# A change to a kernel

A Trainium2 kernel in Tile for eight cores. Each change is traced through the code before it is run; then its result is given, and at the end why.

## The inputs

From the reference program:

~~~python
D_MODEL = 1024
BATCH = 1
SEQ = 256
DEPTH = 2
D_MIX = 2 * D_MODEL
D_SSD = D_MIX // 2
SSD_HEAD_DIM = 64
SSD_HEADS = D_SSD // SSD_HEAD_DIM
SSD_GROUPS = 2
SSD_HEADS_PER_GROUP = SSD_HEADS // SSD_GROUPS
SSD_STATE = 128
SSD_CHUNK = 128
CONV_WIDTH = 4
D_CONV = D_SSD + 2 * SSD_GROUPS * SSD_STATE
D_SGU = D_MIX - D_SSD
SGU_HEAD_DIM = 128
SGU_HEADS = D_SGU // SGU_HEAD_DIM
SGU_CHUNK = 128
D_IN_PROJ = D_SSD + D_CONV + SSD_HEADS + 2 * D_SGU
D_FF = 3584
N_EXPERTS = 8
TOP_K = 2
N_DENSE = (DEPTH + 1) // 2
N_MOE = DEPTH // 2
EPS = 1e-6
kernel_name = 'hymba_style_ssd_gmlp_moe_trunk'
_drawn_inputs = setup_float32
def setup_float32(seed: int = 0) -> dict:
    key = jax.random.key(0)
    ks = jax.random.split(key, 24)
    f32 = jnp.float32
    def nrm(k, shape, scale):
        return jax.random.normal(k, shape, f32) * scale
    def gain(k, shape):
        return 1.0 + 0.02 * jax.random.normal(k, shape, f32)
    dt0 = jnp.exp(jax.random.uniform(ks[5], (DEPTH, SSD_HEADS), f32, np.log(1e-3), np.log(1e-1)))
    dt_bias = dt0 + jnp.log(-jnp.expm1(-dt0))
    a_log = jnp.log(jax.random.uniform(ks[6], (DEPTH, SSD_HEADS), f32, 1.0, 16.0))
    return {
        'x': jax.random.normal(ks[0], (BATCH, SEQ, D_MODEL), f32),
        'norm_mix_g': gain(ks[1], (DEPTH, D_MODEL)),
        'w_in': nrm(ks[2], (DEPTH, D_MODEL, D_IN_PROJ), D_MODEL ** -0.5),
        'conv_w': nrm(ks[3], (DEPTH, CONV_WIDTH, D_CONV), CONV_WIDTH ** -0.5),
        'conv_b': nrm(ks[4], (DEPTH, D_CONV), 0.02),
        'dt_bias': dt_bias,
        'a_log': a_log,
        'd_skip': gain(ks[7], (DEPTH, SSD_HEADS)),
        'ssd_norm_g': gain(ks[8], (DEPTH, D_SSD)),
        'sgu_norm_g': gain(ks[9], (DEPTH, D_SGU)),
        'sgu_norm_b': nrm(ks[10], (DEPTH, D_SGU), 0.02),
        'w_spatial': nrm(ks[11], (DEPTH, SGU_HEADS, SGU_CHUNK, SGU_CHUNK), SGU_CHUNK ** -0.5),
        'b_spatial': gain(ks[12], (DEPTH, SGU_HEADS, SGU_CHUNK)),
        'sgu_out_g': gain(ks[13], (DEPTH, D_SGU)),
        'w_out': nrm(ks[14], (DEPTH, D_MIX, D_MODEL), D_MIX ** -0.5),
        'norm_ffn_g': gain(ks[15], (DEPTH, D_MODEL)),
        'ffn_w_gate': nrm(ks[16], (N_DENSE, D_MODEL, D_FF), D_MODEL ** -0.5),
        'ffn_w_up': nrm(ks[17], (N_DENSE, D_MODEL, D_FF), D_MODEL ** -0.5),
        'ffn_w_down': nrm(ks[18], (N_DENSE, D_FF, D_MODEL), D_FF ** -0.5),
        'moe_w_router': nrm(ks[19], (N_MOE, D_MODEL, N_EXPERTS), D_MODEL ** -0.5),
        'moe_w_gate': nrm(ks[20], (N_MOE, N_EXPERTS, D_MODEL, D_FF), D_MODEL ** -0.5),
        'moe_w_up': nrm(ks[21], (N_MOE, N_EXPERTS, D_MODEL, D_FF), D_MODEL ** -0.5),
        'moe_w_down': nrm(ks[22], (N_MOE, N_EXPERTS, D_FF, D_MODEL), D_FF ** -0.5),
        'final_norm_g': gain(ks[23], (D_MODEL,)),
    }
def setup_float32(seed=0):
    import zlib
    import numpy as np
    out = dict(_drawn_inputs(seed))
    spreads = {}
    factors = {'d_skip': 2.914, 'sgu_norm_g': 4.143, 'sgu_norm_b': 2.927, 'final_norm_g': 2.905}
    for name, (base, spread) in spreads.items():
        noise = np.random.default_rng([zlib.crc32(name.encode()), seed]).standard_normal(out[name].shape)
        drawn = base * np.exp(spread * noise) if base else spread * noise
        out[name] = __import__('jax').numpy.asarray(drawn.astype(out[name].dtype))
    for name, factor in factors.items():
        out[name] = (out[name] * factor).astype(out[name].dtype)
    return out
def setup_inputs():
    return {k: jnp.asarray(v).astype(jnp.bfloat16) for k, v in setup_float32(0).items()}
~~~

## The kernel

This version passes the check below.

~~~python
from concourse import mybir
import concourse.bass as bass
from concourse.masks import make_identity
AX = ("core_a", "core_b", "hbm")
G = [list(range(8))]
bf = mybir.dt.bfloat16
f32 = mybir.dt.float32
i32 = mybir.dt.int32
ALU = mybir.AluOpType
ACT = mybir.ActivationFunctionType
X = mybir.AxisListType.X
EPS = 1e-6
DEPTH_DMA = 4
def input_shard_spec():
    v = (None, AX)
    return {
        "norm_ffn_g": v, "dt_bias": v, "a_log": v, "d_skip": v, "ssd_norm_g": v,
        "sgu_norm_g": v, "sgu_norm_b": v, "sgu_out_g": v,
        "w_spatial": (None, AX, None, None), "b_spatial": (None, AX, None),
        "ffn_w_gate": (None, None, AX), "ffn_w_up": (None, None, AX), "ffn_w_down": (None, AX, None),
        "moe_w_router": (None, AX, None),
        "moe_w_gate": (None, None, None, AX), "moe_w_up": (None, None, None, AX),
        "moe_w_down": (None, None, AX, None),
        "final_norm_g": (AX,),
    }
def kernel(tc, ins, outs):
    nc = tc.nc
    V, S, PE, PL = nc.vector, nc.scalar, nc.tensor, nc.gpsimd
    out = outs[0]
    with (
        tc.sbuf_pool(name="const", bufs=1) as cp,
        tc.sbuf_pool(name="wp", bufs=1) as wp,
        tc.sbuf_pool(name="wk", bufs=1) as wk,
        tc.sbuf_pool(name="sm", bufs=2) as sm,
    ):
        pid = nc.sync.partition_id()
        pida = nc.scalar.partition_id()
        pidv = nc.vector.partition_id()
        SYNC = mybir.DependencyInfo(mybir.DependencyClass.Sync, mybir.DependencyReason.DATA)
        hist = []
        def wload(o, i):
            d = nc.sync.dma_start(out=o, in_=i)
            depth = 8 if len(hist) < 20 else DEPTH_DMA
            if len(hist) >= depth:
                tc.add_manual_dep(d.ins, hist[-depth].ins.name, SYNC, reason="throttle")
            hist.append(d)
            return d
        idb = cp.tile([128, 128], bf, name="idb")
        make_identity(nc, idb[:])
        idf = cp.tile([128, 128], f32, name="idf")
        make_identity(nc, idf[:])
        LT = cp.tile([128, 128], f32, name="LT")
        PL.memset(LT[:], 1.0)
        PL.affine_select(LT[:], LT[:], [[1, 128]], ALU.is_ge, 0.0, base=0, channel_multiplier=-1)
        MN = cp.tile([128, 128], f32, name="MN")
        PL.memset(MN[:], 0.0)
        PL.affine_select(MN[:], MN[:], [[1, 128]], ALU.is_ge, -1e30, base=0, channel_multiplier=-1)
        epsc = cp.tile([128, 1], f32, name="epsc")
        V.memset(epsc[:], EPS)
        dum = cp.tile([128, 1], f32, name="dum")
        ltb = cp.tile([128, 128], bf, name="ltb")
        PL.memset(ltb[:], 1.0)
        PL.affine_select(ltb[:], ltb[:], [[1, 128]], ALU.is_gt, 0.0, base=0, channel_multiplier=-1)
        iota9 = cp.tile([128, 9], f32, name="iota9")
        PL.iota(iota9[:], [[1, 9]], base=0, channel_multiplier=0, allow_small_or_imprecise_dtypes=True)
        iot = cp.tile([128, 512], mybir.dt.float16, name="iot")
        PL.iota(iot[:], [[1, 512]], base=0, channel_multiplier=0, allow_small_or_imprecise_dtypes=True)
        def tabload():
            S.add_instruction(mybir.InstLoadActFuncSet(name=nc.get_next_instruction_name(), ins=[], outs=[], act_func_set_id=6))
        ms = tc.manual_schedule(engines={mybir.EngineType.PE, mybir.EngineType.Activation, mybir.EngineType.DVE})
        ms.__enter__()
        xt = wk.tile([128, 8, 130], f32, name="xt", tag="pay8", bufs=2)[:].rearrange("p a b -> p (a b)")[:, 0:1024].bitcast(bf).rearrange("p (c d) -> p c d", c=2)
        xr = ins["x"][0].rearrange("(c p) d -> p c d", p=128)
        for c in range(2):
            wload(xt[:, c], xr[:, c])
        xs = wk.tile([128, 2, 128], bf, name="xs")
        g0r = cp.tile([16, 128], bf, name="g0r")
        prc = cp.tile([96, 128], bf, name="prc")
        prb = cp.tile([24, 128], bf, name="prb")
        prow = cp.tile([64, 128], bf, name="prow")
        V.memset(prow[:], 0.0)
        S.dma_start(out=g0r[:], in_=ins["norm_mix_g"].rearrange("l (k p) -> (l k) p", p=128))
        S.dma_start(out=prc[:], in_=ins["conv_w"].rearrange("l k (c p) -> (l k c) p", p=128))
        S.dma_start(out=prb[:], in_=ins["conv_b"].rearrange("l (c p) -> (l c) p", p=128))
        tabload()
        ss0 = sm.tile([128, 2], f32, name="ss0")
        junk = wk.tile([128, 1024], bf, name="junk", bufs=1)
        for c in range(2):
            S.activation(junk[:], xt[:, c], ACT.Square, accum_out=ss0[:, c:c + 1])
        bcs = cp.tile([128, 12], bf, name="bcs")
        for i, n in enumerate(("dt_bias", "a_log", "d_skip")):
            PL.dma_start(out=bcs[:, 4 * i:4 * i + 4], in_=ins[n].rearrange("a b -> (a b)").partition_broadcast(128))
        S.dma_start(out=xs[:], in_=xr[:, :, bass.ds(pida * 128, 128)])
        for r, n in ((38, "ssd_norm_g"), (40, "sgu_norm_g"), (42, "sgu_norm_b"), (44, "sgu_out_g"), (46, "norm_ffn_g")):
            PL.dma_start(out=prow[r:r + 2], in_=ins[n][:, :])
        PL.dma_start(out=prow[49:50], in_=ins["final_norm_g"].rearrange("(a b) -> a b", a=1))
        bsB = cp.tile([128, 2, 128], bf, name="bsB")
        PL.dma_start(out=bsB[:], in_=ins["b_spatial"].rearrange("l h i -> (l h i)").partition_broadcast(128).rearrange("p (l i) -> p l i", l=2))
        wsr = cp.tile([128, 2, 128], bf, name="wsr")
        PL.dma_start(out=wsr[:], in_=ins["w_spatial"].rearrange("l h i j -> i (l h) j"))
        wrt = cp.tile([128, 8], bf, name="wrt")
        PL.dma_start(out=wrt[:], in_=ins["moe_w_router"][0])
        win, wout, gu, guf, dn = [], [], [], [], []
        goff = (pid // 4) * 128
        def load_mixer(l):
            w = wp.tile([128, 8, 770], bf, name=f"win{l}", tag="win", bufs=2)
            wi = ins["w_in"][l].rearrange("(k p) f -> p k f", p=128)
            for dst, n, off in ((640, 128, pid * 128 + 3600), (768, 2, pid * 2 + 2560), (512, 128, pid * 128 + 2576), (0, 128, pid * 128 + 1024),
                                (128, 128, goff + 2048), (256, 128, goff + 2304),
                                (384, 128, pid * 128)):
                for kk in ((0, 8),) if n == 2 else ((0, 4), (4, 8)):
                    wload(w[:, kk[0]:kk[1], dst:dst + n], wi[:, kk[0]:kk[1], bass.ds(off, n)])
            win.append(w)
        def load_wout(l):
            w = wp.tile([128, 2, 1024], bf, name=f"wout{l}", tag="wout", bufs=2)
            for i in range(2):
                wload(w[:, i, :], ins["w_out"][l][bass.ds(pid * 128 + 1024 * i, 128), :])
            wout.append(w)
        NG, ND = 4, 3
        gub = [wp.tile([128, 7232], bf, name=f"gub{i}") for i in range(NG)]
        dnb = [wp.tile([128, 4, 1024], bf, name=f"dnb{i}") for i in range(ND)]
        for t in gub:
            V.memset(t[:, 7168:7232], 0.0)
        for t in dnb:
            V.memset(t[64:128, 3], 0.0)
        gsrc = [(ins["ffn_w_gate"][0], ins["ffn_w_up"][0])] + [(ins["moe_w_gate"][0, e], ins["moe_w_up"][0, e]) for e in range(8)]
        dsrc = [ins["ffn_w_down"][0]] + [ins["moe_w_down"][0, e] for e in range(8)]
        def load_gu():
            if len(gu) > 8:
                return
            tf = gub[len(gu) % NG]
            t = tf[:, 0:7168].rearrange("p (k f) -> p k f", k=8)
            for h, src in zip((0, 448), gsrc[len(gu)]):
                r = src.rearrange("(k p) f -> p k f", p=128)
                for kk in range(0, 8, 2):
                    wload(t[:, kk:kk + 2, h:h + 448], r[:, kk:kk + 2, :])
            gu.append(t)
            guf.append(tf)
        def load_dn():
            if len(dn) > 8:
                return
            t, d_ = dnb[len(dn) % ND], dsrc[len(dn)]
            for k in range(3):
                wload(t[:, k], d_[k * 128:k * 128 + 128, :])
            wload(t[0:64, 3], d_[384:448, :])
            dn.append(t)
        load_mixer(0)
        load_wout(0)
        load_gu()
        load_dn()
        load_mixer(1)
        load_wout(1)
        for _ in range(ND - 1):
            load_gu()
            load_dn()
        while len(gu) < NG:
            load_gu()
        oneb = cp.tile([128, 256], bf, name="oneb")
        V.memset(oneb[:], 1.0)
        def newton(v, n, name):
            sh = sm.tile([128, n], i32, name="rsi")
            y = sm.tile([128, n], f32, name="rsy" + name)
            a = sm.tile([128, n], f32, name="rsa")
            def steps():
                V.tensor_scalar(sh[:], v.bitcast(i32), 1, None, op0=ALU.logical_shift_right)
                yield
                V.tensor_scalar(y[:].bitcast(i32), sh[:], -1, 0x5F3759DF, op0=ALU.mult, op1=ALU.add)
                yield
                for _ in range(2):
                    V.tensor_mul(a[:], y[:], y[:])
                    yield
                    V.scalar_tensor_tensor(a[:], a[:], -0.5, v, op0=ALU.mult, op1=ALU.mult)
                    yield
                    V.scalar_tensor_tensor(y[:], a[:], 1.5, y[:], op0=ALU.add, op1=ALU.mult)
                    yield
            return y, steps()
        def rs_act(src, shape, scale, name, pool=None):
            t = (pool or sm).tile(shape, f32, name="rln" + name)
            S.activation(t[:], src, ACT.Ln, scale=scale, bias=epsc[:])
            o = (pool or sm).tile(shape, f32, name="rex" + name)
            S.activation(o[:], t[:], ACT.Exp, scale=-0.5)
            return o
        def table(f):
            if f == ACT.Ln:
                tabload()
            else:
                S.activation(dum[:], epsc[:], f)
        from contextlib import contextmanager
        @contextmanager
        def exchange(*outs):
            with tc.collective(replica_groups=G, shared_outs=[o if isinstance(o, bass.AP) else o[:] for o in outs], sems=len(outs)) as cc:
                left = list(zip(outs, cc.sems))
                def send(src, ag):
                    dst, r = left.pop(0)
                    d_ = dst if isinstance(dst, bass.AP) else dst[:]
                    s_ = src if isinstance(src, bass.AP) else src[:]
                    if ag:
                        cc.remote_dma_broadcast_einops(d_, s_, remote_sem=r, repeat="R p f -> S p R f")
                    else:
                        cc.remote_dma_broadcast_einops(d_, s_, remote_sem=r, rearrange="R p S f -> S p R f")
                    return lambda: cc.wait_inc(r, 16, acquire=[d_])
                yield send
        pp_cm = tc.psum_pool(name="pp", bufs=8)
        pp = pp_cm.__enter__()
        def bank(dt=f32, n=512):
            return pp.tile([128, n], dt, name="ps", tag="ps")
        pb = bank(bf, 1024)
        PE.transpose(pb[:, 0:16], g0r[:], idb[0:16, 0:16])
        g0c = cp.tile([128, 16], f32, name="g0c")
        V.tensor_copy(g0c[:], pb[:, 0:16])
        hT = wk.tile([128, 8, 146], f32, name="hT0", tag="hT", bufs=2)[:].rearrange("p a b -> p (a b)")[:, 0:1024].bitcast(bf).rearrange("p (k t) -> p k t", k=8)
        for c in range(2):
            pxs = [bank(bf, 1024) for _ in range(2)]
            for k in range(8):
                PE.transpose(pxs[k // 4][:, (k % 4) * 128:(k % 4) * 128 + 128], xt[:, c, k * 128:k * 128 + 128], idb[:])
            for h in range(2):
                V.tensor_tensor(hT[:, 4 * h:4 * h + 4, c * 128:c * 128 + 128], pxs[h][:, 0:512].rearrange("p (k t) -> p k t", k=4),
                                g0c[:, 4 * h:4 * h + 4].unsqueeze(2).to_broadcast([128, 4, 128]), op=ALU.mult)
        bcf = cp.tile([128, 12], f32, name="bcf")
        V.tensor_copy(bcf[:], bcs[:])
        pc = cp.tile([128, 64], f32, name="pc")
        pch = cp.tile([128, 64], f32, name="pch")
        dcol = cp.tile([128, 2], f32, name="dcol")
        dg = cp.tile([128, 32, 128], bf, name="dg")
        hres = wk.tile([128, 256], f32, name="hres0", tag="hres", bufs=2)
        wsT = cp.tile([128, 2, 128], bf, name="wsT")
        RR = cp.tile([128, 2, 128], f32, name="R")
        def params0():
            S.activation(bcf[:, 4:8], bcs[:, 4:8], ACT.Exp)
            V.tensor_scalar_mul(bcf[:, 4:8], bcf[:, 4:8], -1.0)
        def params1():
            pb = bank(bf, 1024)
            PE.transpose(pb[:, 0:64], prow[:], idb[0:64, 0:64])
            PE.transpose(pb[:, 64:160], prc[:], idb[0:96, 0:96])
            PE.transpose(pb[:, 160:184], prb[:], idb[0:24, 0:24])
            V.tensor_copy(pc[:], pb[:, 0:64])
            pcv = cp.tile([128, 10, 12], f32, name="pcv")
            V.tensor_copy(pcv[:].rearrange("p a c -> p (a c)"), pb[:, 64:184])
            for i, o in enumerate((pidv, pidv // 4 + 8, pidv // 4 + 10)):
                V.tensor_copy(pc[:, 8 + 8 * i:16 + 8 * i].unsqueeze(2), pcv[:, 0:8, bass.ds(o, 1)])
                V.tensor_copy(pc[:, 32 + 2 * i:34 + 2 * i].unsqueeze(2), pcv[:, 8:10, bass.ds(o, 1)])
            V.tensor_copy(pc[:, 48:49], g0c[:, bass.ds(pidv + 8, 1)])
            dsr = bcf[:, 8:12].rearrange("p (l h) -> p h l", h=2)
            V.tensor_scalar_mul(dcol[0:64], dsr[0:64, 0], 0.5)
            V.tensor_scalar_mul(dcol[64:128], dsr[64:128, 1], 0.5)
            V.tensor_scalar_mul(pch[:], pc[:], 0.5)
        def diags(l, step=lambda: None):
            for i in range(3):
                step()
                for k in range(4):
                    V.tensor_scalar_mul(dg[:, l * 16 + i * 5 + k], idb[:], pc[:, 8 + i * 8 + l * 4 + k:9 + i * 8 + l * 4 + k])
                step()
                V.tensor_scalar_mul(dg[:, l * 16 + i * 5 + 4], idb[:], pc[:, 32 + 2 * i + l:33 + 2 * i + l])
            V.tensor_scalar_mul(dg[:, l * 16 + 15], idb[:], dcol[:, l:l + 1])
        def params2():
            px = bank(bf, 1024)
            for c in range(2):
                PE.transpose(px[:, c * 128:c * 128 + 128], xs[:, c], idb[:])
            S.copy(hres[:], px[:, 0:256])
            pw = bank(bf, 1024)
            for l in range(2):
                PE.transpose(pw[:, l * 128:l * 128 + 128], wsr[:, l], idb[:])
                V.tensor_mul(wsT[:, l], pw[:, l * 128:l * 128 + 128], LT[:])
            pr = bank()
            for l in range(2):
                PE.matmul(pr[:, l * 128:l * 128 + 128], lhsT=oneb[:, 0:128], rhs=wsT[:, l], start=True, stop=True)
                V.scalar_tensor_tensor(RR[:, l], pr[:, l * 128:l * 128 + 128], pc[:, 42 + l:43 + l], bsB[:, l], op0=ALU.mult, op1=ALU.add)
        def gains(l):
            V.tensor_scalar_mul(wout[l][:, 0], wout[l][:, 0], pch[:, 38 + l:39 + l])
            V.tensor_scalar_mul(wout[l][:, 1], wout[l][:, 1], pc[:, 44 + l:45 + l])
        def rows(cols, n, p=None, off=0):
            p = p or bank()
            for j in range(n):
                PE.matmul(p[:, off + j * 128:off + j * 128 + 128], lhsT=cols[:, j:j + 1].to_broadcast([128, 128]), rhs=idf[:], start=True, stop=True)
            return p
        def mixer(l, hT, ssum, hres):
            w = win[l]
            z0 = wk.tile([128, 8, 130], f32, name="z0", tag="z8", bufs=2)
            z1 = wk.tile([128, 8, 130], f32, name="z1", tag="z8", bufs=2)
            vsa = wk.tile([128, 8, 4], f32, name="vsa")
            hTn = wk.tile([128, 1168], f32, name="hTg", tag="hT", bufs=2)[:, 0:1168 if l else 1040].rearrange("p (r f) -> p r f", r=8)
            with exchange(vsa, z0, z1, hTn) as send:
                return mixer_body(l, hT, ssum, hres, w, z0, z1, vsa, hTn, send)
        def mixer_body(l, hT, ssum, hres, w, z0, z1, vsa, hTn, send):
            T = lambda shape, dt, name, bufs=1: wk.tile(shape, dt, name=name, bufs=bufs)
            rs = rs_act(ssum, [128, 2], 1.0 / 1024, "c")
            if l == 0:
                params0()
            pv = bank()
            for c in range(2):
                for k in range(8):
                    PE.matmul(pv[:, c * 256:c * 256 + 130], lhsT=hT[:, k, c * 128:c * 128 + 128], rhs=w[:, k, 640:770], start=k == 0, stop=k == 7)
            if l == 0:
                params1()
            rp = rows(rs, 2)
            rB = T([128, 256], f32, "rB")
            V.tensor_copy(rB[:], rp[:, 0:256])
            if l == 0:
                diags(0)
            def proj(off):
                p = bank()
                for k in range(8):
                    PE.matmul(p[:, 0:256], lhsT=w[:, k, off:off + 128], rhs=hT[:, k, 0:256], start=k == 0, stop=k == 7)
                return p
            dtp = T([128, 4], f32, "dtp")
            for c in range(2):
                V.scalar_tensor_tensor(dtp[:, 2 * c:2 * c + 2], pv[:, c * 256 + 128:c * 256 + 130], rs[:, c:c + 1], bcf[:, 2 * l:2 * l + 2], op0=ALU.mult, op1=ALU.add)
            ab = sm.tile([128, 4], f32, name="ab")
            V.scalar_tensor_tensor(ab[:], dtp[:], -1.0, dtp[:], op0=ALU.mult, op1=ALU.max)
            S.activation(ab[:], ab[:], ACT.Exp, scale=-1.0)
            S.activation(ab[:], ab[:], ACT.Ln, bias=1.0)
            vg = T([128, 2, 128], f32, "vg")
            vst = T([128, 4], f32, "vst")
            for c in range(2):
                S.activation(vg[:, c], pv[:, c * 256:c * 256 + 128], ACT.Gelu, scale=rs[:, c:c + 1], accum_out=vst[:, 2 * c:2 * c + 1])
            pu = proj(512)
            px = proj(0)
            V.scalar_tensor_tensor(dtp[:], dtp[:], 0.0, ab[:], op0=ALU.max, op1=ALU.add)
            da = T([128, 4], f32, "da")
            V.tensor_tensor(da[:].rearrange("p (c h) -> p c h", c=2), dtp[:].rearrange("p (c h) -> p c h", c=2), bcf[:, 4 + 2 * l:6 + 2 * l].unsqueeze(1).to_broadcast([128, 2, 2]), op=ALU.mult)
            us = T([128, 256], f32, "us")
            V.tensor_mul(us[:], pu[:, 0:256], rB[:])
            S.activation(us[:], us[:], ACT.Gelu)
            table(ACT.Tanh if l == 9 else ACT.Exp)
            xp = T([128, 3, 260], bf, "xp")
            V.memset(xp[:, :, 0:3], 0.0)
            for c in range(2):
                jk = sm.tile([128, 128], f32, name="jk", bufs=1)
                V.tensor_tensor_reduce(jk[:], vg[:, c], vg[:, c], 1.0, 0.0, op0=ALU.mult, op1=ALU.add, accum_out=vst[:, 2 * c + 1:2 * c + 2])
            wait_v = send(vst, True)
            V.tensor_mul(xp[:, 0, 3:259], px[:, 0:256], rB[:])
            pcs = bank()
            for j in range(4):
                PE.matmul(pcs[:, j * 128:j * 128 + 128], lhsT=da[:, j:j + 1].to_broadcast([128, 128]), rhs=LT[:], start=True, stop=True)
            pcc = bank()
            PE.matmul(pcc[:, 0:4], lhsT=LT[:], rhs=da[:], start=True, stop=True)
            pB = proj(128)
            pC = proj(256)
            ncs = T([128, 4], f32, "ncs")
            V.tensor_scalar_mul(ncs[:], pcc[:, 0:4], -1.0)
            sg = T([128, 4, 128], f32, "sg")
            for j in range(4):
                V.scalar_tensor_tensor(sg[:, j], pcs[:, j * 128:j * 128 + 128], ncs[:, j:j + 1], MN[:], op0=ALU.add, op1=ALU.add)
            dte = T([128, 2], f32, "dte")
            V.tensor_tensor(dte[:], pcs[:].rearrange("p (j s) -> p j s", j=4)[:, 0:2, 127], ncs[:, 0:2], op=ALU.add)
            V.tensor_mul(xp[:, 1, 3:259], pB[:, 0:256], rB[:])
            DT = T([128, 4, 128], bf, "DT")
            S.activation(DT[:], sg[:], ACT.Exp)
            ecs = T([128, 2, 128], bf, "ecs")
            S.activation(ecs[:], pcs[:, 256:512].rearrange("p (j s) -> p j s", j=2), ACT.Exp)
            S.activation(dte[:], dte[:], ACT.Exp)
            vs = T([128, 4], f32, "vs")
            mu = T([128, 2], f32, "mu")
            va = T([128, 2], f32, "va")
            nm = T([128, 2], f32, "nm")
            rv, nw = newton(va[:], 2, "v")
            def ln_steps():
                wait_v()
                V.tensor_reduce(vs[:], vsa[:].rearrange("p r s -> p s r"), axis=X, op=ALU.add)
                vs2 = vs[:].rearrange("p (c s) -> p s c", s=2)
                yield
                V.tensor_scalar_mul(mu[:], vs2[:, 0], 1.0 / 1024)
                yield
                V.tensor_mul(va[:], mu[:], mu[:])
                yield
                V.scalar_tensor_tensor(va[:], vs2[:, 1], 1.0 / 1024, va[:], op0=ALU.mult, op1=ALU.subtract)
                yield
                V.tensor_scalar(va[:], va[:], 0.0, EPS, op0=ALU.max, op1=ALU.add)
                yield
                yield from nw
                V.scalar_tensor_tensor(nm[:], mu[:], -1.0, rv[:], op0=ALU.mult, op1=ALU.mult)
            ln = ln_steps()
            def step():
                next(ln, None)
            V.tensor_mul(xp[:, 2, 3:259], pC[:, 0:256], rB[:])
            step()
            xc = T([128, 3, 256], bf, "xc")
            def conv(i):
                p = bank()
                for k in range(4):
                    PE.matmul(p[:, 0:256], lhsT=dg[:, l * 16 + i * 5 + k], rhs=xp[:, i, k:k + 256], start=k == 0, stop=False)
                PE.matmul(p[:, 0:256], lhsT=dg[:, l * 16 + i * 5 + 4], rhs=oneb[:, 0:256], start=False, stop=True)
                th = T([128, 256], f32, "th", 2)
                S.activation(th[:], p[:, 0:256], ACT.Tanh, scale=0.5)
                return p, th
            def convout(i, p, th):
                V.scalar_tensor_tensor(xc[:, i], th[:], 1.0, p[:, 0:256], op0=ALU.add, op1=ALU.mult)
            cx = conv(0)
            cB = conv(1)
            if l == 0:
                gains(0)
            convout(0, *cx)
            step()
            pz = proj(384)
            step()
            convout(1, *cB)
            step()
            cC = conv(2)
            dth = T([128, 4], f32, "dth")
            V.tensor_scalar_mul(dth[:], dtp[:], 0.5)
            step()
            dtx = T([128, 2], f32, "dtx")
            V.tensor_mul(dtx[:], dth[:, 0:2], dte[:])
            step()
            zs = T([128, 256], f32, "zs")
            V.tensor_mul(zs[:], pz[:, 0:256], rB[:])
            ptr = bank(bf, 1024)
            for c in range(2):
                PE.transpose(ptr[:, c * 128:c * 128 + 128], xc[:, 0, c * 128:c * 128 + 128], idb[:])
            PE.transpose(ptr[:, 256:384], xc[:, 1, 0:128], idb[:])
            step()
            convout(2, *cC)
            for _ in ln:
                pass
            thz = T([128, 256], f32, "thz")
            S.activation(thz[:], zs[:], ACT.Tanh, scale=0.5)
            pcb = bank()
            for c in range(2):
                PE.matmul(pcb[:, c * 128:c * 128 + 128], lhsT=xc[:, 1, c * 128:c * 128 + 128], rhs=xc[:, 2, c * 128:c * 128 + 128], start=True, stop=True)
            xdt = T([128, 2, 128], bf, "xdt")
            xde = T([128, 128], bf, "xde")
            btk = T([128, 128], bf, "btk")
            for h in range(2):
                S.activation(xde[:, h * 64:h * 64 + 64], ptr[:, h * 64:h * 64 + 64], ACT.Copy, scale=dtx[:, h:h + 1])
            S.activation(btk[:], ptr[:, 256:384], ACT.Copy, scale=0.5)
            for h in range(2):
                for c in range(2):
                    S.activation(xdt[:, c, h * 64:h * 64 + 64], ptr[:, c * 128 + h * 64:c * 128 + h * 64 + 64], ACT.Copy, scale=dth[:, 2 * c + h:2 * c + h + 1])
            ce = T([128, 2, 128], bf, "ce")
            V.scalar_tensor_tensor(ce[:], xc[:, 2, 128:256].unsqueeze(1).to_broadcast([128, 2, 128]), 0.5, ecs[:], op0=ALU.mult, op1=ALU.mult)
            sc = T([128, 4, 128], bf, "sc")
            def scores(c):
                V.scalar_tensor_tensor(sc[:, 2 * c:2 * c + 2], pcb[:, c * 128:c * 128 + 128].unsqueeze(1).to_broadcast([128, 2, 128]), 0.25, DT[:, 2 * c:2 * c + 2], op0=ALU.mult, op1=ALU.mult)
            scores(0)
            scores(1)
            V.scalar_tensor_tensor(zs[:], thz[:], 1.0, zs[:], op0=ALU.add, op1=ALU.mult)
            if l == 0:
                params2()
            pst = bank()
            PE.matmul(pst[:, 0:128], lhsT=btk[:], rhs=xde[:], start=True, stop=True)
            st = T([128, 128], bf, "st")
            V.tensor_copy(st[:], pst[:, 0:128])
            py = bank()
            PE.matmul(py[:, 0:256], lhsT=dg[:, l * 16 + 15], rhs=xc[:, 0], start=True, stop=False, skip_group_check=True)
            for h in range(2):
                o = py[h * 64:h * 64 + 64]
                PE.matmul(o[:, 0:128], lhsT=xdt[:, 0, h * 64:h * 64 + 64], rhs=sc[:, h], start=False, stop=False, skip_group_check=True)
                PE.matmul(o[:, 128:256], lhsT=xdt[:, 1, h * 64:h * 64 + 64], rhs=sc[:, 2 + h], start=False, stop=False, skip_group_check=True)
                PE.matmul(o[:, 128:256], lhsT=st[:, h * 64:h * 64 + 64], rhs=ce[:, h], start=False, stop=True, skip_group_check=True)
            y = T([128, 2, 256], bf, "y")
            sq = T([128, 2, 256], bf, "sq")
            V.tensor_mul(y[:, 0], py[:, 0:256], zs[:])
            vn = T([128, 2, 128], bf, "vn")
            for c in range(2):
                S.activation(vn[:, c], vg[:, c], ACT.Identity, scale=rv[:, c:c + 1], bias=nm[:, c:c + 1])
            pg = bank()
            for c in range(2):
                PE.matmul(pg[:, c * 128:c * 128 + 128], lhsT=vn[:, c], rhs=wsT[:, l], start=True, stop=True)
            S.activation(sq[:, 0], y[:, 0], ACT.Square)
            zz = [z0, z1]
            wz = [None, None]
            def outproj(i, mid=None):
                pay = wk.tile([128, 8, 130], f32, name=f"pay{i}", tag="pay8", bufs=2)
                pw_ = []
                for m2 in range(4):
                    p = bank()
                    for mm in range(2):
                        m = 2 * m2 + mm
                        PE.matmul(p[:, mm * 256:mm * 256 + 256], lhsT=wout[l][:, i, m * 128:m * 128 + 128], rhs=y[:, i], start=True, stop=True)
                    pw_.append(p)
                pss = bank()
                for c in range(2):
                    PE.matmul(pss[:, c:c + 1], lhsT=sq[:, i, c * 128:c * 128 + 128], rhs=oneb[:, 0:1], start=True, stop=True)
                for m2 in range(4):
                    dst = pay[:, 2 * m2:2 * m2 + 2, 0:128].bitcast(bf)
                    src = pw_[m2][:].rearrange("p (a b) -> p a b", a=2)
                    if m2 % 2:
                        S.copy(dst, src)
                    else:
                        V.tensor_copy(dst, src)
                    if m2 == 1 and mid:
                        mid()
                V.tensor_scalar_mul(pay[:, :, 128:130], pss[:, 0:2].unsqueeze(1).to_broadcast([128, 8, 2]), 0.25 if i == 0 else 1.0)
                wz[i] = send(pay, False)
            def sgu_y():
                gt = T([128, 256], f32, "gt")
                V.scalar_tensor_tensor(gt[:].rearrange("p (c i) -> p c i", c=2), pg[:, 0:256].rearrange("p (c i) -> p c i", c=2), pc[:, 40 + l:41 + l], RR[:, l].unsqueeze(1).to_broadcast([128, 2, 128]), op0=ALU.mult, op1=ALU.add)
                V.tensor_mul(y[:, 1], gt[:], us[:])
                S.activation(sq[:, 1], y[:, 1], ACT.Square)
            outproj(0, sgu_y)
            outproj(1)
            table(ACT.Ln)
            hn = wk.tile([128, 256], f32, name="hn", tag="hres", bufs=2)
            for i in range(2):
                z = zz[i]
                wz[i]()
                st_ = sm.tile([128, 2], f32, name="st_")
                V.tensor_reduce(st_[:], z[:, :, 128:130].rearrange("p r s -> p s r"), axis=X, op=ALU.add)
                ry = rs_act(st_[:], [128, 2], 1.0 / 1024, "y")
                p, pr = bank(), bank()
                for r in range(8):
                    PE.matmul(p[:, 0:256], lhsT=idb[:], rhs=z[:, r, 0:128].bitcast(bf), start=r == 0, stop=r == 7)
                    if r == 3:
                        rows(ry, 2, pr)
                rBy = T([128, 256], f32, "rBy")
                S.copy(rBy[:], pr[:, 0:256])
                tt = T([128, 256], f32, "tt")
                V.tensor_mul(tt[:], p[:, 0:256], rBy[:])
                if i == 0:
                    V.tensor_add(hn[:], tt[:], hres[:])
                else:
                    V.tensor_add(hn[:], tt[:], hn[:])
            if l == 0:
                return hn, *share(hn, pc[:, 46:47], hTn, send)
            return hn, *share_tok(hn, hTn, send)
        def share_tok(hn, hTf, send):
            wrg = cp.tile([128, 8], f32, name="wrg")
            V.tensor_scalar_mul(wrg[:], wrt[:], pc[:, 47:48])
            RF = cp.tile([128, 136], f32, name="RF")
            V.memset(RF[:], 0.0)
            V.tensor_copy(RF[:, 0:128], idf[:])
            V.tensor_copy(RF[:, 128:136], wrg[:])
            gffr = bank()
            PE.matmul(gffr[:, 0:128], lhsT=pc[:, 47:48].to_broadcast([128, 128]), rhs=idf[:], start=True, stop=True)
            PE.matmul(gffr[:, 128:256], lhsT=pc[:, 49:50].to_broadcast([128, 128]), rhs=idf[:], start=True, stop=True)
            gB = cp.tile([128, 2, 128], f32, name="gBr")
            V.tensor_copy(gB[:].rearrange("p a b -> p (a b)"), gffr[:, 0:256])
            h3t = wk.tile([128, 2, 128], f32, name="h3t")
            pay = wk.tile([128, 292], bf, name="pay3")
            stt = wk.tile([128, 2, 9], f32, name="stt")
            for c in range(2):
                p = bank()
                PE.matmul(p[:, 0:136], lhsT=hn[:, c * 128:c * 128 + 128], rhs=RF[:], start=True, stop=True)
                V.tensor_mul(pay[:, c * 128:c * 128 + 128], p[:, 0:128], gB[:, 0])
                jk = sm.tile([128, 128], f32, name="jk", bufs=1)
                S.activation(jk[:], p[:, 0:128], ACT.Square, accum_out=stt[:, c, 8:9])
                S.copy(stt[:, c, 0:8], p[:, 128:136])
                S.copy(h3t[:, c], p[:, 0:128])
            V.tensor_copy(pay[:, 256:292].bitcast(f32), stt[:].rearrange("p c s -> p (c s)"))
            send(pay[:].bitcast(f32), True)()
            return hTf, (h3t, gB)
        def share(hn, gcol, hTf, send):
            pay = wk.tile([128, 130], f32, name="pay", bufs=2)
            V.tensor_scalar_mul(pay[:, 0:128].bitcast(bf), hn[:], gcol)
            sq = wk.tile([128, 256], bf, name="hsq")
            S.activation(sq[:], hn[:], ACT.Square)
            ps = bank()
            for c in range(2):
                PE.matmul(ps[:, c:c + 1], lhsT=sq[:, c * 128:c * 128 + 128], rhs=oneb[:, 0:1], start=True, stop=True)
            V.tensor_copy(pay[:, 128:130], ps[:, 0:2])
            send(pay, True)()
            ss = sm.tile([128, 2], f32, name="hss")
            V.tensor_reduce(ss[:], hTf[:, :, 128:130].rearrange("p r s -> p s r"), axis=X, op=ALU.add)
            return hTf.bitcast(bf), ss[:]
        def ffn_up(g, hT, rB, act):
            for m in range(4):
                mw = 64 if m == 3 else 128
                pgu = bank()
                for j in range(2):
                    for k in range(8):
                        PE.matmul(pgu[0:mw, j * 256:j * 256 + 256], lhsT=g[:, k, j * 448 + m * 128:j * 448 + m * 128 + mw], rhs=hT[:, k, 0:256], start=k == 0, stop=k == 7)
                gs = wk.tile([128, 256], f32, name="gs", bufs=2)
                V.tensor_mul(gs[0:mw], pgu[0:mw, 0:256], rB[0:mw])
                sl = wk.tile([128, 256], f32, name="sl", bufs=2)
                S.activation(sl[0:mw], gs[0:mw], ACT.Silu)
                V.tensor_mul(gs[0:mw], pgu[0:mw, 256:512], rB[0:mw])
                V.tensor_mul(act[0:mw, m], gs[0:mw], sl[0:mw])
        hres, hT, ss = mixer(0, hT, ss0[:], hres)
        z = wk.tile([128, 1040], f32, name="z", tag="z8", bufs=2)[:, 0:1024].bitcast(bf).rearrange("p (r t) -> p r t", r=8)
        hTn = wk.tile([128, 1168], f32, name="hTg", tag="hT", bufs=2)[:, 0:1040].rearrange("p (r f) -> p r f", r=8)
        ex = exchange(z, hTn)
        send = ex.__enter__()
        rs = rs_act(ss, [128, 2], 1.0 / 1024, "c")
        table(ACT.Silu)
        rp = rows(rs, 2)
        rB = wk.tile([128, 256], f32, name="rBf")
        V.tensor_copy(rB[:], rp[:, 0:256])
        act = wk.tile([128, 4, 256], bf, name="act", bufs=2)
        ffn_up(gu[0], hT, rB, act)
        table(ACT.Ln)
        diags(1)
        gains(1)
        part = wk.tile([128, 1040], f32, name="part", tag="pay8", bufs=2)[:, 0:1024].bitcast(bf).rearrange("p (r t) -> p r t", r=8)
        for m2 in range(4):
            p = bank()
            for mm in range(2):
                m = 2 * m2 + mm
                for k in range(4):
                    kw = 64 if k == 3 else 128
                    PE.matmul(p[:, mm * 256:mm * 256 + 256], lhsT=dn[0][0:kw, k, m * 128:m * 128 + 128], rhs=act[0:kw, k], start=k == 0, stop=k == 3)
            dst = part[:, 2 * m2:2 * m2 + 2].rearrange("p a b -> p (a b)")
            if m2 % 2:
                S.copy(dst, p[:])
            else:
                V.tensor_copy(dst, p[:])
        load_gu()
        load_dn()
        send(part, False)()
        p = bank()
        for r in range(8):
            PE.matmul(p[:, 0:256], lhsT=idb[:], rhs=z[:, r], start=r == 0, stop=r == 7)
        hn = wk.tile([128, 256], f32, name="hn", tag="hres", bufs=2)
        V.tensor_add(hn[:], p[:, 0:256], hres[:])
        hres = hn
        hT, ss = share(hres, pc[:, 48:49], hTn, send)
        ex.__exit__(None, None, None)
        hres, hTf, (h3t, gB) = mixer(1, hT, ss, hres)
        ms.__exit__(None, None, None)
        hk = hTf.bitcast(bf)
        pp_cm.__exit__(None, None, None)
        pp_cm = tc.psum_pool(name="pm", bufs=1)
        pm = pp_cm.__enter__()
        M8 = [pm.tile([128, 512], f32, name=f"m{i}") for i in range(8)]
        lg = wk.tile([128, 2, 9], f32, name="lg")
        V.tensor_reduce(lg[:].rearrange("p c s -> p (c s)"), hk[:, :, 256:292].bitcast(f32).rearrange("p r s -> p s r"), axis=X, op=ALU.add)
        mx = wk.tile([128, 2, 8], f32, name="mx")
        mi = wk.tile([128, 2, 8], mybir.dt.uint32, name="mi")
        for c in range(2):
            V.max(mx[:, c], lg[:, c, 0:8])
            V.max_index(mi[:, c], mx[:, c], lg[:, c, 0:8])
        mif = wk.tile([128, 2, 2], f32, name="mif")
        V.tensor_copy(mif[:], mi[:, :, 0:2])
        io = iota9[:].unsqueeze(1).unsqueeze(1).to_broadcast([128, 2, 2, 9])
        mb_ = mif[:].unsqueeze(3).to_broadcast([128, 2, 2, 9])
        OH = wk.tile([128, 2, 2, 9], bf, name="OH")
        GT = wk.tile([128, 2, 2, 9], bf, name="GT")
        V.tensor_tensor(OH[:], io, mb_, op=ALU.is_equal)
        V.tensor_tensor(GT[:], io, mb_, op=ALU.is_gt)
        pos = M8[7]
        for c in range(3):
            o = pos[:, c * 9:c * 9 + 9]
            seq = [(oneb[:, 0:128], GT[:, a, b]) for a in range(2) for b in range(2)]
            if c < 2:
                seq += [(ltb[:], OH[:, c, b]) for b in range(2)]
            if c == 1:
                seq += [(oneb[:, 0:128], OH[:, 0, b]) for b in range(2)]
            for q, (a, b) in enumerate(seq):
                PE.matmul(o, lhsT=a, rhs=b, start=q == 0, stop=q == len(seq) - 1)
        offf = wk.tile([128, 9], f32, name="offf")
        V.tensor_copy(offf[:], pos[:, 18:27])
        offi = wk.tile([128, 9], i32, name="offi")
        V.tensor_copy(offi[:], pos[:, 18:27])
        ncf = wk.tile([128, 8], f32, name="ncf")
        V.tensor_sub(ncf[:], offf[:, 1:9], offf[:, 0:8])
        nci = wk.tile([128, 8], i32, name="nci")
        V.tensor_scalar_max(nci[:], ncf[:], 1.0)
        pr_ = wk.tile([128, 2, 2, 9], f32, name="pr_")
        V.tensor_tensor(pr_[:], OH[:], pos[:, 0:18].rearrange("p (c e) -> p c e", c=2).unsqueeze(2).to_broadcast([128, 2, 2, 9]), op=ALU.mult)
        sl4 = wk.tile([128, 2, 2], f32, name="sl4")
        V.tensor_reduce(sl4[:], pr_[:], axis=X, op=ALU.add)
        OB = wk.tile([128, 1024], bf, name="OB", tag="junk", bufs=1)[:].rearrange("p (c s) -> p c s", c=2)
        o2 = wk.tile([128, 2, 512], bf, name="o2")
        for c in range(2):
            V.tensor_scalar(o2[:, c], iot[:], sl4[:, c, 1:2], None, op0=ALU.is_equal)
            V.scalar_tensor_tensor(OB[:, c], iot[:], sl4[:, c, 0:1], o2[:, c], op0=ALU.is_equal, op1=ALU.add)
        rs = rs_act(lg[:, :, 8], [128, 2], 1.0 / 1024, "c")
        htn = wk.tile([128, 8, 146], f32, name="htn", tag="hT", bufs=2)[:].rearrange("p a b -> p (a b)")[:, 0:1024].bitcast(bf).rearrange("p (c k t) -> p c k t", c=2, k=8)
        V.tensor_scalar_mul(htn[:, 0], hk[:, :, 0:128], rs[:, 0:1])
        S.activation(htn[:, 1], hk[:, :, 128:256], ACT.Copy, scale=rs[:, 1:2])
        XT = wp.tile([128, 8, 770], bf, name="XT", tag="win", bufs=2)
        PL.memset(XT[:, :, 512:768], 0.0)
        for k in range(8):
            p = M8[k]
            for c in range(2):
                PE.matmul(p[:], lhsT=htn[:, c, k], rhs=OB[:, c], start=c == 0, stop=c == 1)
            if k % 2:
                S.copy(XT[:, k, 0:512], p[:])
            else:
                V.tensor_copy(XT[:, k, 0:512], p[:])
        dl = wk.tile([128, 2], f32, name="dl")
        V.tensor_sub(dl[:], mx[:, :, 0], mx[:, :, 1])
        V.tensor_mul(dl[:], dl[:], rs[:])
        w2 = wk.tile([128, 2, 2], f32, name="w2")
        for j in range(2):
            S.activation(w2[:, :, j], dl[:], ACT.Sigmoid, scale=1.0 if j == 0 else -1.0)
        GS = wk.tile([128, 4, 256], bf, name="GS")
        for c in range(2):
            V.tensor_scalar(OB[:, c], iot[:], sl4[:, c, 0:1], w2[:, c, 0:1], op0=ALU.is_equal, op1=ALU.mult)
            V.scalar_tensor_tensor(OB[:, c], o2[:, c], w2[:, c, 1:2], OB[:, c], op0=ALU.mult, op1=ALU.add)
        for b in range(4):
            p = M8[4 + b]
            for c in range(2):
                PE.matmul(p[:, c * 128:c * 128 + 128], lhsT=OB[:, c, b * 128:b * 128 + 128], rhs=idb[:], start=True, stop=True)
            V.tensor_copy(GS[:, b], p[:, 0:256])
        nregs, offr = [], []
        for e in range(8):
            nv = nc.values_load(nci[0:1, e:e + 1], engines=[mybir.EngineType.PE], min_val=1, max_val=256)
            sr = PE.shape_register(e)
            PE.move_shape([sr], [[(1, nv)]])
            nregs.append(sr)
            offr.append(nc.values_load(offi[0:1, e:e + 1], engines=[mybir.EngineType.DVE, mybir.EngineType.Activation], min_val=0, max_val=512))
        zo = wp.tile([128, 8, 770], bf, name="zo", tag="win", bufs=2)
        for e in range(8):
            g, d = guf[1 + e], dn[1 + e]
            xe = wp.tile([128, 2, 1024], bf, name="xe", tag="wout", bufs=2)[:].rearrange("p a (b c) -> p (a b) c", b=4)
            V.tensor_copy(xe, XT[:, :, bass.ds(offr[e], 256)])
            act = wk.tile([128, 4, 256], bf, name="act", bufs=2)
            for h in range(2):
                pgt, put = M8[2 * h], M8[2 * h + 1]
                for ps, c0 in ((pgt, 0), (put, 448)):
                    for m in range(2):
                        f = 2 * h + m
                        for k in range(8):
                            PE.matmul(ps[:, m * 256:m * 256 + 256].shape_from_register(nregs[e]), lhsT=g[:, k * 896 + c0 + f * 128:k * 896 + c0 + f * 128 + 128],
                                      rhs=xe[:, k].shape_from_register(nregs[e]), start=k == 0, stop=k == 7)
                sl = wk.tile([128, 512], f32, name="slm", bufs=2)
                S.activation(sl[:], pgt[:], ACT.Silu)
                V.tensor_mul(act[:, 2 * h:2 * h + 2].rearrange("p a b -> p (a b)"), put[:], sl[:])
            for m2 in range(4):
                p = M8[4 + m2]
                for mm in range(2):
                    m = 2 * m2 + mm
                    for k in range(4):
                        PE.matmul(p[:, mm * 256:mm * 256 + 256].shape_from_register(nregs[e]), lhsT=d[:, k, m * 128:m * 128 + 128],
                                  rhs=act[:, k].shape_from_register(nregs[e]), start=k == 0, stop=k == 3)
                dst = zo[:, 2 * m2:2 * m2 + 2, bass.ds(offr[e], 256)]
                src = p[:].rearrange("p (a b) -> p a b", a=2)
                if m2 % 2:
                    S.copy(dst, src)
                else:
                    V.tensor_copy(dst, src)
            load_gu()
            load_dn()
        zr = gub[1][:, 0:4096].rearrange("p (r t) -> p r t", r=8)
        fin = wk.tile([128, 1168], f32, name="fin", tag="hT", bufs=2)[:, 0:1040].rearrange("p (r f) -> p r f", r=8)
        ex = exchange(zr, fin)
        send = ex.__enter__()
        send(zo[:, :, 0:512], False)()
        py = M8[0]
        for b in range(4):
            for r in range(8):
                PE.matmul(py[:, b * 128:b * 128 + 128], lhsT=zr[:, r, b * 128:b * 128 + 128], rhs=idb[:], start=r == 0, stop=r == 7)
        yb = wk.tile([128, 512], bf, name="yb")
        V.tensor_copy(yb[:], py[:])
        pay = wk.tile([128, 2, 130], bf, name="pay4")
        h4 = wk.tile([128, 2, 128], f32, name="h4")
        st4 = wk.tile([128, 2], f32, name="st4")
        for c in range(2):
            p = M8[1 + c]
            for b in range(4):
                PE.matmul(p[:, 0:128], lhsT=GS[:, b, c * 128:c * 128 + 128], rhs=yb[:, b * 128:b * 128 + 128], start=b == 0, stop=b == 3)
            V.tensor_add(h4[:, c], p[:, 0:128], h3t[:, c])
            jk = sm.tile([128, 128], f32, name="jk", bufs=1)
            S.activation(jk[:], h4[:, c], ACT.Square, accum_out=st4[:, c:c + 1])
            V.tensor_mul(pay[:, c, 0:128], h4[:, c], gB[:, 1])
        V.tensor_copy(pay[:, :, 128:130].bitcast(f32), st4[:].unsqueeze(2))
        send(pay[:].bitcast(f32).rearrange("p c f -> p (c f)"), True)()
        ex.__exit__(None, None, None)
        f4 = fin.bitcast(bf).rearrange("p r (c f) -> p r c f", c=2)
        ss = sm.tile([128, 2], f32, name="hss")
        for c in range(2):
            V.tensor_reduce(ss[:, c:c + 1], f4[:, :, c, 128:130].bitcast(f32).rearrange("p r s -> p (r s)"), axis=X, op=ALU.add)
        rs = rs_act(ss[:], [128, 2], 1.0 / 1024, "c")
        o = wk.tile([128, 8, 146], f32, name="o", tag="hT", bufs=2)[:].rearrange("p a b -> p (a b)")[:, 0:1024].bitcast(bf).rearrange("p (c t) -> p c t", c=2)
        for c in range(2):
            V.tensor_scalar_mul(o[:, c].rearrange("p (r f) -> p r f", r=8), f4[:, :, c, 0:128], rs[:, c:c + 1])
            nc.sync.dma_start(out=out[0, c * 128:c * 128 + 128, :], in_=o[:, c])
        pp_cm.__exit__(None, None, None)
~~~

## The check

Each version is built for the chip and then run in the instruction-level simulator with its race detector on. The run must end, and the outputs must be finite and agree with the reference within bounds. A version can fail by a data race, a semaphore race, a deadlock, NaN or inf, wrong values, a read of memory that it has not written, or a refusal by the build. The simulator fills memory that was never written with NaN and refuses most reads of bytes that still belong to an earlier tile. Tile gives a tile its slot at its first write; tiles of one tag take their slots in the order in which the code first writes them, while other ready work may be reordered; a deadlock over slots is found when the kernel is built.

## Change 1, to the kernel above

~~~diff
--- before.py
+++ after.py
@@ -217,7 +217,6 @@
                 V.tensor_tensor(hT[:, 4 * h:4 * h + 4, c * 128:c * 128 + 128], pxs[h][:, 0:512].rearrange("p (k t) -> p k t", k=4),
                                 g0c[:, 4 * h:4 * h + 4].unsqueeze(2).to_broadcast([128, 4, 128]), op=ALU.mult)
         bcf = cp.tile([128, 12], f32, name="bcf")
-        V.tensor_copy(bcf[:], bcs[:])
         pc = cp.tile([128, 64], f32, name="pc")
         pch = cp.tile([128, 64], f32, name="pch")
         dcol = cp.tile([128, 2], f32, name="dcol")
@@ -230,20 +229,14 @@
             V.tensor_scalar_mul(bcf[:, 4:8], bcf[:, 4:8], -1.0)
         def params1():
             pb = bank(bf, 1024)
-            PE.transpose(pb[:, 0:64], prow[:], idb[0:64, 0:64])
-            PE.transpose(pb[:, 64:160], prc[:], idb[0:96, 0:96])
-            PE.transpose(pb[:, 160:184], prb[:], idb[0:24, 0:24])
-            V.tensor_copy(pc[:], pb[:, 0:64])
+            PE.transpose(pb[:, 0:96], prc[:], idb[0:96, 0:96])
+            PE.transpose(pb[:, 96:120], prb[:], idb[0:24, 0:24])
             pcv = cp.tile([128, 10, 12], f32, name="pcv")
-            V.tensor_copy(pcv[:].rearrange("p a c -> p (a c)"), pb[:, 64:184])
+            V.tensor_copy(pcv[:].rearrange("p a c -> p (a c)"), pb[:, 0:120])
             for i, o in enumerate((pidv, pidv // 4 + 8, pidv // 4 + 10)):
                 V.tensor_copy(pc[:, 8 + 8 * i:16 + 8 * i].unsqueeze(2), pcv[:, 0:8, bass.ds(o, 1)])
                 V.tensor_copy(pc[:, 32 + 2 * i:34 + 2 * i].unsqueeze(2), pcv[:, 8:10, bass.ds(o, 1)])
             V.tensor_copy(pc[:, 48:49], g0c[:, bass.ds(pidv + 8, 1)])
-            dsr = bcf[:, 8:12].rearrange("p (l h) -> p h l", h=2)
-            V.tensor_scalar_mul(dcol[0:64], dsr[0:64, 0], 0.5)
-            V.tensor_scalar_mul(dcol[64:128], dsr[64:128, 1], 0.5)
-            V.tensor_scalar_mul(pch[:], pc[:], 0.5)
         def diags(l, step=lambda: None):
             for i in range(3):
                 step()
@@ -251,8 +244,17 @@
                     V.tensor_scalar_mul(dg[:, l * 16 + i * 5 + k], idb[:], pc[:, 8 + i * 8 + l * 4 + k:9 + i * 8 + l * 4 + k])
                 step()
                 V.tensor_scalar_mul(dg[:, l * 16 + i * 5 + 4], idb[:], pc[:, 32 + 2 * i + l:33 + 2 * i + l])
+            if l == 0:
+                dsr = bcf[:, 8:12].rearrange("p (l h) -> p h l", h=2)
+                V.tensor_scalar_mul(dcol[0:64], dsr[0:64, 0], 0.5)
+                V.tensor_scalar_mul(dcol[64:128], dsr[64:128, 1], 0.5)
             V.tensor_scalar_mul(dg[:, l * 16 + 15], idb[:], dcol[:, l:l + 1])
         def params2():
+            pb = bank(bf, 1024)
+            PE.transpose(pb[:, 0:64], prow[:], idb[0:64, 0:64])
+            V.tensor_copy(pc[:, 38:48], pb[:, 38:48])
+            V.tensor_copy(pc[:, 49:50], pb[:, 49:50])
+            V.tensor_scalar_mul(pch[:], pc[:], 0.5)
             px = bank(bf, 1024)
             for c in range(2):
                 PE.transpose(px[:, c * 128:c * 128 + 128], xs[:, c], idb[:])
@@ -285,18 +287,16 @@
             T = lambda shape, dt, name, bufs=1: wk.tile(shape, dt, name=name, bufs=bufs)
             rs = rs_act(ssum, [128, 2], 1.0 / 1024, "c")
             if l == 0:
+                params1()
+                V.tensor_copy(bcf[:], bcs[:])
                 params0()
             pv = bank()
             for c in range(2):
                 for k in range(8):
                     PE.matmul(pv[:, c * 256:c * 256 + 130], lhsT=hT[:, k, c * 128:c * 128 + 128], rhs=w[:, k, 640:770], start=k == 0, stop=k == 7)
-            if l == 0:
-                params1()
             rp = rows(rs, 2)
             rB = T([128, 256], f32, "rB")
             V.tensor_copy(rB[:], rp[:, 0:256])
-            if l == 0:
-                diags(0)
             def proj(off):
                 p = bank()
                 for k in range(8):
@@ -318,6 +318,8 @@
             V.scalar_tensor_tensor(dtp[:], dtp[:], 0.0, ab[:], op0=ALU.max, op1=ALU.add)
             da = T([128, 4], f32, "da")
             V.tensor_tensor(da[:].rearrange("p (c h) -> p c h", c=2), dtp[:].rearrange("p (c h) -> p c h", c=2), bcf[:, 4 + 2 * l:6 + 2 * l].unsqueeze(1).to_broadcast([128, 2, 2]), op=ALU.mult)
+            if l == 0:
+                diags(0)
             us = T([128, 256], f32, "us")
             V.tensor_mul(us[:], pu[:, 0:256], rB[:])
             S.activation(us[:], us[:], ACT.Gelu)
@@ -388,6 +390,7 @@
             cx = conv(0)
             cB = conv(1)
             if l == 0:
+                params2()
                 gains(0)
             convout(0, *cx)
             step()
@@ -434,8 +437,6 @@
             scores(0)
             scores(1)
             V.scalar_tensor_tensor(zs[:], thz[:], 1.0, zs[:], op0=ALU.add, op1=ALU.mult)
-            if l == 0:
-                params2()
             pst = bank()
             PE.matmul(pst[:, 0:128], lhsT=btk[:], rhs=xde[:], start=True, stop=True)
             st = T([128, 128], bf, "st")
~~~

### Trace

**Step 1. The hunks.**
- Hunk 1 removes the early `V.tensor_copy(bcf[:], bcs[:])`.
- Hunk 2 (`params1`) drops the transpose of `prow` and the whole-tile copy `V.tensor_copy(pc[:], pb[:, 0:64])`. It shifts `prc` and `prb` to `pb` columns 0:96 and 96:120, and drops the `dcol` and `pch` writes.
- Hunk 3 puts `dcol` into `diags` under `l == 0`. `params2` gains a bank `pb`, the `prow` transpose, copies to `pc[:, 38:48]` and `pc[:, 49:50]`, and `V.tensor_scalar_mul(pch[:], pc[:], 0.5)`.
- Hunk 4 calls `params1()`, the `bcf` copy and `params0()` before `pv`, and removes the later `params1()` and `diags(0)`.
- Hunk 5 calls `diags(0)` after `da`.
- Hunk 6 calls `params2()` before `gains(0)`.
- Hunk 7 removes the later `params2()`.

**Step 2. bcf.** Does any read come before the moved copy? The first readers are `params0` (`S.activation(bcf[:, 4:8], bcs[:, 4:8], ACT.Exp)`) and then `dtp`. The copy of 12 columns stands directly before `params0()`. Exp then overwrites 4:8 and the multiply negates them. Columns 0:4 serve `dtp` and 8:12 serve `dcol`. Tile orders the V and S accesses of this tile. Closed by the call order in `mixer_body`.

**Step 3. params1 columns.** The `prc` transpose has input [96,128], so its output is [128,96] at 0:96. The `prb` transpose gives 24 columns at 96:120. The total is 120 = 10*12, matching `pcv`. The former range 64:184 was the same 120 columns, so `pcv[:, 0:8]` is still conv_w and `pcv[:, 8:10]` conv_b. Both offsets are even, with unit step and even runs, so the paired 2-byte transpose writes land on whole words. Identity slices `idb[0:96, 0:96]` and `idb[0:24, 0:24]` fit.

The destinations of the loop are, for i=0, `pc` 8:16 and 32:34; for i=1, 16:24 and 34:36; for i=2, 24:32 and 36:38. The last copy writes column 48. After `params1`, the written columns of `pc` are therefore 8:38 and 48.

**Step 4. diags(0) moved.** It reads `pc[:, 8 + i * 8 + l * 4 + k ...]`: at i=0, k=0 column 8; at i=1, k=0 column 16; at i=2, k=3 column 27. The bias columns are 32, 34 and 36. All were written in `params1`. `dg` is first read by `conv(0)`, which comes after `diags(0)`. `dcol` halves are written from `bcf[:, 8:12]` immediately before `dg[:, l * 16 + 15]` is formed, and column 1 of `dcol` is filled at l=0 for the later `diags(1)`. Nothing is early here.

**Step 5. Users of the prow columns.** Columns 38 to 47 and 49 now arrive in `params2`, just before `gains(0)`. `gains(0)` reads `pch[:, 38:39]` and `pc[:, 44:45]`; `RR` reads `pc[:, 42 + l:43 + l]` inside `params2` after the copy; `sgu_y` reads 40; `share` reads 46; `share_tok` reads 47 and 49. All follow. The copy 38:48 ends before 48, so the pid-dependent column 48 from `params1` survives. The row for 48 in `prow` is zero from the memset, and it is not copied.

**Step 6. PSUM slots around params2.** Does the added bank make a slot cycle? From `pcs`, the allocations are: 1 `pcs`, 2 `pcc`, 3 `pB`, 4 `pC`, 5 `cx`, 6 `cB`, 7 `pb`, 8 `px`, 9 `pw`, 10 `pr`, 11 `pz`, 12 `cC`, 13 `ptr`, 14 `pcb`.

With eight slots, the tile eight before `pw` is `pcs`, whose readers `sg`, `dte` and `ecs` are already issued. The tile eight before `pr` is `pcc`, read by `ncs`. Eight before `pz` and `cC` are `pB` and `pC`, both read by the `xp` multiplies. Eight before `ptr` is `cx`, whose last reader `convout(0)` precedes it; eight before `pcb` is `cB`, read by `convout(1)`. Every release stands earlier in program order, so no cycle appears. At the front, the `params1` bank is released by the `pcv` copy before long.

**Step 7. Waits and the tag `hres`.** The first `step()` already runs `wait_v()` on V ahead of `params2`; `send(vst, True)` precedes it, and nothing in `params2` feeds that send. The later steps of `ln` continue unchanged. `hres0` is still first written before `hn` takes the tag's second slot. `wsT` is still written before `pg`. No wait was removed with a block.

**Step 8. The full-width pch multiply.** `V.tensor_scalar_mul(pch[:], pc[:], 0.5)` reads all 64 columns. Which ones have been written by then?
- `params1`: 8:38 and 48.
- `params2`: 38:48 and 49.
- Together: 8:50.

Columns 0:8 and 50:64 remain, 22 columns by 128 partitions. Before the change they came from `V.tensor_copy(pc[:], pb[:, 0:64])`, which copied the zero rows of `prow`; that was the sole writer of 0:8 and 50:64, and it is gone. No memset of `pc` exists: `pc = cp.tile([128, 64], f32, name="pc")` only names the tile. The memset of `prow` fills the source, not `pc`. The pool `cp` has `bufs=1` and the tile has its own name, so no earlier tile left finite data there.

The multiply therefore reads SBUF bytes that the kernel has not written, and they hold NaN. It does so on every schedule, since no later instruction writes those columns either.

**Step 9. Does it reach an output?** `pch` is read only at `pch[:, 38 + l:39 + l]`, columns 38 and 39, which are valid. The NaN lands in `pch` 0:8 and 50:64 and is not propagated, so outputs would be right if the read were tolerated. The check, however, counts a read of unwritten memory as a failure in itself, and NaN on the way as another. The first event is the read.

**Step 10. Weighing.** The moves of `bcf`, `dcol`, `diags`, banks and waits all close. One fault remains, certain on every schedule: `pch[:]` from `pc[:]` with columns 0:8 and 50:64 unwritten. The forecast is a stop at that multiply in `params2` of layer 0 for a read of never-written memory. NaN found in its result is the nearest alternative, and a pass is possible only if harmless unwritten reads are let through.

Verdict before the run: it reads memory that it has not written, or goes out of bounds (chance of passing: 8 in 100).

### Result

The version read memory that it had not written, or went out of bounds.

~~~text
concourse.bass_interp.WorkerFailure: Worker process crashed during simulation: 1 (exit code 1), 2 (exit code 1), 3 (exit code 1), 4 (exit code 1), 5 (exit code 1), 6 (exit code 1), 7 (exit code 1), 8 (exit code 1)
Worker 1 raised RuntimeError: Attempt to read data for sbuf tensor pc_303 (id: 42) accessed memory that's partially uninitialized
(The other workers' errors are in this exception's `raised`, and on stderr.)
~~~

## Trying a fix

Step 8 found this fault. The sbuf tensor `pc_303` in worker 1's message is the tile `pc`, and "partially uninitialized" fits its unwritten columns 0:8 and 50:64 in the full-width `pch` multiply. Only `pch` columns 38 and 39 have a reader, so the multiply can be narrowed.

~~~diff
--- before.py
+++ after.py
@@ -255,5 +255,5 @@
             V.tensor_copy(pc[:, 38:48], pb[:, 38:48])
             V.tensor_copy(pc[:, 49:50], pb[:, 49:50])
-            V.tensor_scalar_mul(pch[:], pc[:], 0.5)
+            V.tensor_scalar_mul(pch[:, 38:40], pc[:, 38:40], 0.5)
             px = bank(bf, 1024)
             for c in range(2):
~~~

The new operand 38:40 lies inside the copy of 38:48 just above, and `gains(0)` and `gains(1)` read exactly those two columns. All other reads of `pc` are narrow and hit written columns. No tile, bank or wait is added. What remains is a fault hidden behind the first stop, such as in the earlier `params2` or the moved `params1`; the slot order closes by count, so a pass is likely. Chance of passing: 93 in 100.

The patched version passed the check.

The pass confirms that the full-width multiply was the failing read and that no second fault stood behind it in this check; the patched version was not run on a chip. The patch cures the fault by keeping the multiply off the unwritten columns. It adds no order and gives up nothing of the change, since `gains` reads just `pch` columns 38 and 39.

## Why change 1 failed

The deciding rule is the check's own: a version can fail by a read of memory that it has not written, even where nothing uses the result. Before the change, `V.tensor_copy(pc[:], pb[:, 0:64])` gave all 64 columns of `pc` a value, zeros from the memset of `prow` included, ahead of the full-width multiply.

A chip would likely not be harmed (not run): the multiply is elementwise, and the code never reads the 22 garbage columns of `pch`. Only the checker objects.

The trace in hindsight. Step 8 decided it: the full-width multiply against the written columns, 30 + 1 + 10 + 1 = 42 of 64, leaving 22, which recounts correctly. Step 9's claim that `pch` is read only at `pch[:, 38 + l:39 + l]` also holds, in `gains` alone.

Step 7 is false in "runs `wait_v()` on V": by default the wait_inc behind it executes nothing and holds no engine; the `V.tensor_reduce` of `vsa`, which is acquired, is what waits. Its conclusion is unaffected. Step 2 is false in a detail: the activation that it quotes from `params0` reads `bcs` and only writes `bcf`; the first reader of `bcf` is the multiply by -1.0 after it, which also follows the moved copy, so that conclusion stands.

The result settles Step 10's doubt between a stop at the read and NaN in the product. The pass of the patched version shows that the moves closed in Steps 2 to 7 satisfy this check together; no run tested any of them alone.

To carry over. When a whole-tile copy is narrowed to the columns in use, list the columns still written and compare them with every remaining read of that tile, full-width or not, even one whose extra results are never used.
